# A change to a kernel

A Trainium2 kernel in Tile for eight cores. Each change is traced through the code before it is run; then its result is given, and at the end why.

## The inputs

From the reference program:

~~~python
D_MODEL = 1024
BATCH = 1
SEQ = 512
DEPTH = 1
DEC_BATCH = 1
DEC_SEQ = 1024
PAST_LEN = 128
D_MIX = D_MODEL
D_HYENA = D_MIX // 2
D_RET = D_MIX - D_HYENA
HYENA_ORDER = 2
N_RET_HEADS = 4
RET_HEAD_DIM = D_RET // N_RET_HEADS
RET_CHUNK = 128
D_FF = 2816
FILT_EMB = 33
FILT_BANDS = (FILT_EMB - 1) // 2
FILT_HIDDEN = 64
ROPE_BASE = 10000.0
NORM_EPS = 1e-6
HYENA_TARGET = 1e-2
FAST_DECAY_PCT = 0.3
SLOW_DECAY_PCT = 1.5
D_IN = (HYENA_ORDER + 1) * D_HYENA + 4 * D_RET
kernel_name = 'hybrid_hyena_retention_encoder'
~~~

The reference program's inputs, by name, type and shape, before any split over the cores:

~~~text
x_prompt: bfloat16 [1, 512, 1024]
x_sample: bfloat16 [1, 1024, 1024]
ffn1_pre_g: bfloat16 [1, 1024]
ffn1_w1: bfloat16 [1, 1024, 2816]
ffn1_w3: bfloat16 [1, 1024, 2816]
ffn1_w2: bfloat16 [1, 2816, 1024]
ffn1_post_g: bfloat16 [1, 1024]
mix_pre_g: bfloat16 [1, 1024]
w_in: bfloat16 [1, 1024, 3584]
short_w: bfloat16 [1, 3, 1536]
short_b: bfloat16 [1, 1536]
filt_w1: bfloat16 [1, 33, 64]
filt_b1: bfloat16 [1, 64]
filt_w2: bfloat16 [1, 64, 64]
filt_b2: bfloat16 [1, 64]
filt_w3: bfloat16 [1, 64, 64]
filt_b3: bfloat16 [1, 64]
filt_w4: bfloat16 [1, 64, 2048]
filt_freq: bfloat16 [1, 64]
hyena_bias: bfloat16 [1, 2, 512]
ret_log_decay_f: bfloat16 [1, 4]
ret_log_decay_b: bfloat16 [1, 4]
w_out: bfloat16 [1, 1024, 1024]
mix_post_g: bfloat16 [1, 1024]
ffn2_pre_g: bfloat16 [1, 1024]
ffn2_w1: bfloat16 [1, 1024, 2816]
ffn2_w3: bfloat16 [1, 1024, 2816]
ffn2_w2: bfloat16 [1, 2816, 1024]
ffn2_post_g: bfloat16 [1, 1024]
~~~

## The kernel

This version passes the check below. Parts that the changes do not touch are left out, as marked.

~~~python
import math
from contextlib import ExitStack
import ml_dtypes
import numpy as np
import concourse.bass as bass
import concourse.tile as tile
from concourse import mybir
from concourse.libnrt import ArmIdentity
from concourse.kernels.custom_comms.operand import get_peer_info
from concourse.kernels.custom_comms.mesh import (
    tile_mesh_allgather_device,
    tile_mesh_alltoall_device,
)
BF = mybir.dt.bfloat16
I32 = mybir.dt.int32
F32 = mybir.dt.float32
AF = mybir.ActivationFunctionType
OP = mybir.AluOpType
GROUPS = [list(range(8))]
EPS = 1e-6
D = 1024
FF = 2816
NFT = FF // 128
NT = 192
ALL8 = ("core_a", "core_b", "hbm")
MAGIC = 12582912.0
LNEXP = "natural_log_exp_and_others"
ACT = mybir.EngineType.Activation
def input_shard_spec():
    return {
        "x_prompt": (None, ALL8, None),
        "x_sample": (None, ALL8, None),
        "hyena_bias": (None, None, ALL8),
        "ret_log_decay_f": (None, ("core_a", "core_b")),
        "ret_log_decay_b": (None, ("core_a", "core_b")),
    }
def _bf(a):
    return np.ascontiguousarray(np.asarray(a, dtype=np.float32).astype(ml_dtypes.bfloat16))
def _f32(a):
    return np.ascontiguousarray(np.asarray(a, dtype=np.float32))
def _dft(L):
    H = L // 2
    n = np.arange(H) + 0.5
    m = {}
    for par, nm in ((0, "E"), (1, "O")):
# ... lines 46 to 50 left out
    T = H // 128
    def pack(ms):
        a = np.stack(ms)
        return a.reshape(4, T, 128, H).transpose(2, 0, 1, 3).reshape(128, 4 * T * H)
    return pack([m[o] for o in order]), pack([m[o].T for o in order])
def _tables():
# ... lines 57 to 71 left out
        be = (np.cos(phi) - np.sin(phi)).reshape(-1, 128)
# ... lines 73 to 78 left out
    for j in range(6):
        L = 1024 if j < 4 else 512
# ... lines 81 to 113 left out
def kernel(tc, ins, outs):
    nc = tc.nc
    pid = nc.partition_id()
    PE, V, S, G, SP = nc.tensor, nc.vector, nc.scalar, nc.gpsimd, nc.sync
# ... lines 118 to 120 left out
    with order, stack, nc.allow_non_contiguous_dma(reason="small vectors"):
        P = stack.enter_context(tc.sbuf_pool(name="persist", bufs=1))
        W = stack.enter_context(tc.sbuf_pool(name="wts", bufs=8))
        N = stack.enter_context(tc.sbuf_pool(name="norm", bufs=2))
# ... lines 125 to 127 left out
        def mmt(shape, dt=F32):
            return psM.tile(shape, dt, name="mm", tag="m")
        def flt(shape, dt=F32):
            return psS.tile(shape, dt, name="fl", tag="s")
        def acct(shape):
            return psA.tile(shape, F32, name="acc", tag="a")
        def sst(shape=(128, NT)):
            return psS.tile(list(shape), F32, name="ss", tag="s")
        def wt(shape):
            return W.tile(shape, BF, name="w", tag="w")
        xs = P.tile([128, D], BF, name="xs", tag="xs")
        xp = P.tile([64, D], BF, name="xp", tag="xp")
        mats = P.tile([128, 768], BF, name="mats")
        ident, anti, swp, ones, mean10, mean7 = (mats[:, i * 128 : (i + 1) * 128] for i in range(6))
        A = stack.enter_context(tc.sbuf_pool(name="act", bufs=4))
        class Ffn:
            def __init__(self, nm, wt):
                self.wt = wt
                self.w1 = ins[nm + "_w1"][0].rearrange("(k p) f -> p k f", p=128)
                self.w3 = ins[nm + "_w3"][0].rearrange("(k p) f -> p k f", p=128)
                self.w2 = ins[nm + "_w2"][0].rearrange("(f p) d -> p f d", p=128)
                self.xg = self.rs = None
                self.Y = [acct([128, 2, NT]) for _ in range(4)]
                self.pend = []
                self.w = {}
            def down(self):
                f, a, w2c, j = self.pend.pop(0)
                for dk in range(8):
                    PE.matmul(
                        self.Y[dk // 2][:, dk % 2, :],
                        w2c[:, j, dk * 128 : (dk + 1) * 128],
                        a[:],
                        start=(f == 0 and dk % 2 == 0),
                        stop=(f == NFT - 1),
                        skip_group_check=True,
                    )
            def load(self, c, part):
                if part == 0:
                    self.w[c] = [self.wt([128, 8, 256]), self.wt([128, 8, 256]), self.wt([128, 2, D])]
                if part < 2:
                    src = (self.w1, self.w3)[part][:, :, c * 256 : (c + 1) * 256]
                else:
                    src = self.w2[:, 2 * c : 2 * c + 2, :]
                SP.dma_start(out=self.w[c][part][:], in_=src)
            def chunk(self, c):
                if c not in self.w:
                    for part in range(3):
                        self.load(c, part)
                for j in range(2):
                    self.tile(c, j)
            def tile(self, c, j):
                w1c, w3c, w2c = self.w[c]
                ps = mmt([128, 2, NT])
                for i, w in enumerate((w1c, w3c)):
                    for k in range(8):
                        PE.matmul(ps[:, i, :], w[:, k, j * 128 : (j + 1) * 128], self.xg[:, k, :], start=(k == 0), stop=(k == 7))
                t1 = A.tile([128, NT], F32, name="t1", tag="t1")
                V.tensor_tensor(t1[:], ps[:, 0, :], self.rs[:], OP.mult)
                s = A.tile([128, NT], BF, name="s", tag="s")
                S.activation(s[:], t1[:], AF.Silu)
                a = A.tile([128, NT], BF, name="a", tag="a")
                V.tensor_tensor(a[:], ps[:, 1, :], s[:], OP.mult)
                self.pend.append((2 * c + j, a, w2c, j))
                if len(self.pend) > 2:
                    self.down()
            def finish(self):
                preload(self.pend[-1][1])
                for dk in range(8):
                    for f, a, w2c, j in self.pend:
                        PE.matmul(
                            self.Y[dk // 2][:, dk % 2, :],
                            w2c[:, j, dk * 128 : (dk + 1) * 128],
                            a[:],
                            start=False,
                            stop=(f == NFT - 1),
                            skip_group_check=True,
                        )
        gst0 = P.tile([8, 128], BF, name="gst0")
        gst = P.tile([40, 128], BF, name="gst")
        gst2 = P.tile([16, 128], BF, name="gst2")
        brow = P.tile([1, 192], BF, name="brow")
        ctab = P.tile([128, 486], F32, name="ctab")
        rot = ctab[:, 0:384].rearrange("p (a b) -> p a b", a=2)
        coef, misc, sel = ctab[:, 384:420], ctab[:, 420:422], ctab[:, 422:486]
        lgt = P.tile([128, 2], BF, name="lgt")
        hbr = P.tile([1, 2, 64], BF, name="hbr")
        wst = ExitStack()
        W1 = wst.enter_context(tc.sbuf_pool(name="wts1", bufs=13))
        Q = wst.enter_context(tc.sbuf_pool(name="filt", bufs=1))
        win = Q.tile([128, 12, 64], F32, name="win")
        zf = Q.tile([66, 2, 768], BF, name="zf", tag="gp")
        fw1 = Q.tile([66, 128], BF, name="fw1")
        fw2 = Q.tile([128, 128], BF, name="fw2")
        fw3 = Q.tile([128, 128], BF, name="fw3")
        fw4 = Q.tile([128, 2, 256], BF, name="fw4")
        def wt1(shape):
            return W1.tile(shape, BF, name="w1", tag="w1")
        names = ["ffn1_pre_g", "ffn1_post_g", "mix_pre_g", "mix_post_g", "ffn2_pre_g", "ffn2_post_g"]
        S.dma_start(out=mats[:, 0:128], in_=tab["mats"][:, 0:128])
        SP.dma_start(out=xs[:], in_=ins["x_sample"][0])
        SP.dma_start(out=xp[:], in_=ins["x_prompt"][0])
        S.dma_start(out=gst0[:], in_=ins[names[0]][0].rearrange("(a b) -> a b", b=128))
        S.dma_start(out=mats[:, 128:768], in_=tab["mats"][:, 128:768])
        for i, n in enumerate(names[1:]):
            G.dma_start(out=gst[8 * i : 8 * i + 8, :], in_=ins[n][0].rearrange("(a b) -> a b", b=128))
        epsb = P.tile([128, 1], F32, name="epsb")
        one1 = P.tile([128, 1], F32, name="one1")
        dum = P.tile([128, 1], F32, name="dum")
# ... lines 236 to 241 left out
        wz = P.tile([128, 512], BF, name="wz", tag="sq")
# ... lines 243 to 248 left out
        def later(out, in_):
            tiny.append((out, in_))
# ... lines 251 to 259 left out
        for t, n in ((fw2, "filt_w2"), (fw3, "filt_w3")):
            for h in range(2):
                later(t[h * 64 : h * 64 + 64, h * 64 : h * 64 + 64], ins[n][0])
        later(lgt[:, 0:1], ins["ret_log_decay_f"][0:1, 0:1].broadcast_to([128, 1]))
        later(lgt[:, 1:2], ins["ret_log_decay_b"][0:1, 0:1].broadcast_to([128, 1]))
        later(hbr[:], ins["hyena_bias"][:, :, :])
        for c in range(4):
# ... lines 267 to 274 left out
        G.dma_start(out=ctab[:], in_=tab["ctab"][bass.ds(pid, 1), :, :].rearrange("o p a -> (o p) a"))
        G.dma_start(out=win[:], in_=tab["win"][bass.ds(pid, 1), :, :].rearrange("o p (a b) -> (o p) a b", a=12))
# ... lines 277 to 283 left out
        xT = P.tile([128, 8, NT], F32, name="xT")
        idf = P.tile([128, 128], F32, name="idf")
        onef = P.tile([128, 128], F32, name="onef")
        G.memset(onef[:], 1.0)
        G.tensor_copy(idf[:], ident)
        gT = P.tile([128, 72], F32, name="gT")
# ... lines 290 to 292 left out
        def rstd_row(out, x, floor):
            l = N.tile([128, NT], F32, name="ln", tag="ln")
            S.activation(l[:], x, AF.Ln, bias=floor)
            S.activation(out, l[:], AF.Exp, scale=-0.5)
        def preload(like):
            with tc.manual_schedule(engines={ACT}):
                S.copy(dum[0 : like.shape[0], :], like[:, 0:1])
                S.preload_act_table_set(LNEXP)
        def tok_sums(ss, sq, k):
            PE.matmul(ss[:], mean10, sq[:, k, :], start=(k == 0), stop=(k == 7))
        def rms(ss, tagn):
            rs = P.tile([128, NT], F32, name="rs" + tagn)
            es = P.tile([128, NT], F32, name="es" + tagn)
            rstd_row(rs[:], ss, epsb[:])
            V.tensor_scalar(es[:], ss, EPS, EPS, OP.add, OP.mult)
            return rs, es
        def first_norm():
            xg = P.tile([128, 8, NT], BF, name="xg1", tag="xg")
            sq = P.tile([128, 8, NT], BF, name="sq1", tag="sq")
            ss = sst()
            for k in range(8):
                ps = psA.tile([128, NT], BF, name="tp", tag="a") if k % 2 else mmt([128, NT], BF)
                PE.transpose(ps[:, 0:128], xs[:, k * 128 : (k + 1) * 128], ident)
                PE.transpose(ps[:, 128:192], xp[:, k * 128 : (k + 1) * 128], ident[0:64, 0:64])
                V.tensor_scalar(xg[:, k, :], ps[:], gT[:, k : k + 1], None, OP.mult)
                S.activation(sq[:, k, :], ps[:], AF.Square)
                if k % 2 == 0:
                    V.tensor_copy(xT[:, k, :], ps[:])
                else:
                    S.copy(xT[:, k, :], ps[:])
                tok_sums(ss, sq, k)
            rs, es = rms(ss[:], "1")
            return xg, rs, es
        def prenorm(x, gcol, tagn):
            xg = P.tile([128, 8, NT], BF, name="xg" + tagn, tag="xg")
            sq = P.tile([128, 8, NT], BF, name="sq" + tagn, tag="sq")
            ss = sst()
            for k in range(8):
                S.activation(xg[:, k, :], x[:, k, :], AF.Copy, scale=gT[:, gcol + k : gcol + k + 1])
                if k in (0, 2, 4):
                    G.tensor_tensor(sq[:, k, :], x[:, k, :], x[:, k, :], OP.mult)
                else:
                    S.activation(sq[:, k, :], x[:, k, :], AF.Square)
                tok_sums(ss, sq, k)
            rs, es = rms(ss[:], tagn)
            return xg, rs, es
        def postnorm(Y, x, g, es, tagn):
            sq = P.tile([128, 8, NT], BF, name="sqp" + tagn, tag="sq")
            ss = sst()
            for b in range(4):
                o = sq[:, 2 * b : 2 * b + 2, :]
                S.activation(o, Y[b][:], AF.Square)
                for j in range(2):
                    k = 2 * b + j
                    tok_sums(ss, sq, k)
            sc = N.tile([128, NT], F32, name="sc", tag="sc")
            if es is not None:
                x2 = N.tile([128, NT], F32, name="x2", tag="x2")
                V.tensor_tensor(x2[:], ss[:], es, OP.add)
                rstd_row(sc[:], x2[:], 0.0)
            else:
                rstd_row(sc[:], ss[:], epsb[:])
            for k in range(8):
                t = N.tile([128, NT], F32, name="t", tag="t")
                V.scalar_tensor_tensor(t[:], Y[k // 2][:, k % 2, :], g[:, k : k + 1], sc[:], OP.mult, OP.mult)
                (V if k % 2 == 0 else G).tensor_tensor(x[:, k, :], x[:, k, :], t[:], OP.add)
        xg1, rs1, es1 = first_norm()
        ffn1.xg, ffn1.rs = xg1, rs1
        lg = P.tile([128, 2], F32, name="lg")
        g05 = P.tile([128, 16], F32, name="g05")
        frq = P.tile([128, 1], F32, name="frq")
        bfr = P.tile([128, 3], F32, name="bfr")
        dsc = P.tile([128, 9, 64], BF, name="dsc")
        TS = P.tile([128, 1920], BF, name="TS", tag="xs")
        TP = P.tile([64, 960], BF, name="TP", tag="xp")
        KT = P.tile([128, 2, 2, 12, 64], BF, name="KT")
        FW = P.tile([128, 10240], BF, name="FW")
        def fview(t, T):
            base, H = (0, 512) if T == 4 else (8192, 256)
            return t[:, base : base + 4 * T * H].rearrange("p (m t h) -> p m t h", m=4, t=T)
        sdg = [wt([128, 6, 256]) for _ in range(2)]
        def side():
# ... lines 375 to 389 left out
            for li, w in enumerate((fw1, fw2, fw3)):
                yield
                y = Q.tile([128, 768], F32, name="fy", tag="fy")
# ... lines 393 to 397 left out
                kk = Q.tile([128, 768], F32, name="fk", tag="fk")
# ... lines 399 to 401 left out
                hi = Q.tile([128, 768], BF, name="fhi", tag="fhi%d" % (li % 2))
                if li < 2:
                    S.activation(kk[:], y[:], AF.Sin, scale=two_pi)
                    lo = Q.tile([128, 768], BF, name="flo", tag="flo")
# ... lines 406 to 412 left out
            hw = Q.tile([128, 12, 4, 64], BF, name="hw", tag="hw")
            ab = Q.tile([128, 12, 256], BF, name="ab", tag="ab")
            for j in range(6):
# ... lines 416 to 419 left out
                for gr in range(2):
                    V.tensor_tensor(
                        hw[:, 2 * j + gr], ps[:, gr], win[:, 2 * j + gr, :].unsqueeze(1).broadcast_to([128, 4, 64]), OP.mult
                    )
                S.activation(ab[:, 2 * j : 2 * j + 2, :], hw[:, 2 * j : 2 * j + 2].rearrange("p a b c -> p a (b c)"), AF.Abs)
            for (j0, j1, sc) in ((0, 8, 1.0 / 4096), (8, 12, 1.0 / 2048)):
# ... lines 426 to 437 left out
                rn = Q.tile([128, 2], F32, name="rn", tag="rn")
                V.reciprocal(rn[:], ss[:])
                V.tensor_scalar(rn[:], rn[:], sc, None, OP.mult)
                dgr = Q.tile([128, 256], F32, name="dgr", tag="dgr")
# ... lines 442 to 445 left out
                rnw = Q.tile([128, 256], F32, name="rnw", tag="rnw")
                S.copy(rnw[:], rps[:])
                for jj in range(j0, j1, 2):
                    hj = hw[:, jj : jj + 2].rearrange("p a b c -> p a (b c)")
                    (G if jj % 4 else V).tensor_tensor(hj, hj, rnw[:].unsqueeze(1).broadcast_to([128, 2, 256]), OP.mult)
                row = hw[0:1, j0].rearrange("p (o d) c -> p o d c", d=2)
                V.scalar_tensor_tensor(row[:, :, 0, :], hbr[:], sc, row[:, :, 0, :], OP.mult, OP.add)
                V.memset(row[:, :, 1, :], 0.0)
            yield
            gp = Q.tile([128, 12, 2, 2, 64], BF, name="gp", tag="gp")
            hv = hw[:].rearrange("p j (o d) c -> p j o d c", d=2)
            V.tensor_tensor(gp[:, :, 0], hv[:, :, :, 0, :], hv[:, :, :, 1, :], OP.add)
            G.tensor_tensor(gp[:, :, 1], hv[:, :, :, 0, :], hv[:, :, :, 1, :], OP.subtract)
            gv = gp[:].rearrange("p (j g) a o c -> p j g (a o c)", g=2)
            sd = sdg
            V.tensor_tensor(sd[0][:], gv[:, :, 0, :], gv[:, :, 1, :], OP.add)
            G.tensor_tensor(sd[1][:], gv[:, :, 0, :], gv[:, :, 1, :], OP.subtract)
        steps = side()
        for c in range(11):
# ... lines 465 to 470 left out
            for j in range(2):
                ffn1.tile(c, j)
                if c >= 1:
                    next(steps, None)
        for _ in steps:
            pass
        ffn1.finish()
        postnorm(ffn1.Y, xT, g05[:, 0:8], es1[:], "1")
        xg2, rs2, es2 = prenorm(xT, 16, "2")
        for (T, j0, kt0) in ((4, 0, 0), (2, 4, 8)):
            fv = fview(FW, T)
            for eo in range(2):
                for kt in range(T):
# ... lines 484 to 494 left out
                    m = A.tile([128, 2, 192], F32, name="mk", tag="mk", bufs=2)
# ... lines 496 to 508 left out
        M = mst.enter_context(tc.sbuf_pool(name="mix", bufs=1, reuse_waits="tile"))
        IW = M.tile([128, 10240], BF, name="IW")
        win_ = ins["w_in"][0].rearrange("(k p) c -> p k c", p=128)
        sendH = M.tile([128, 8, 576], BF, name="sendH", tag="c1")
        recvH = M.tile([128, 8, 576], BF, name="recvH", tag="c2")
        rs2b = rs2[:].unsqueeze(1).broadcast_to([128, 2, NT])
        xst = ExitStack()
        WX = xst.enter_context(tc.sbuf_pool(name="wtsx", bufs=7, reuse_waits="tile"))
        def win_cols(c0):
            if 1536 <= c0 < 1536 + 7 * 256:
                w = WX.tile([128, 8, 256], BF, name="wx", tag="wx")
            else:
                w = wt([128, 8, 256])
            SP.dma_start(out=w[:], in_=win_[:, :, c0 : c0 + 256])
            return w
        def proj(w, j):
            ps = acct([128, NT])
            for k in range(8):
                PE.matmul(ps[:], w[:, k, j * 128 : (j + 1) * 128], xg2[:, k, :], start=(k == 0), stop=(k == 7))
            return ps
        hw_ = [win_cols(c * 256) for c in range(6)]
        for i in range(5):
            SP.dma_start(out=IW[:, i * 2048 : (i + 1) * 2048], in_=tab["dft_i"][:, i * 2048 : (i + 1) * 2048])
        rw = [win_cols(1536 + c * 256) for c in range(8)]
        for m in range(12):
            ps = proj(hw_[m // 2], m % 2)
            pr = m % 4
            V.tensor_tensor(
                sendH[:, 2 * pr : 2 * pr + 2, (m // 4) * NT : (m // 4 + 1) * NT],
                ps[:].unsqueeze(1).broadcast_to([128, 2, NT]),
                rs2b,
                OP.mult,
            )
        tile_mesh_alltoall_device(tc, recvH[:], sendH[:], replica_groups=GROUPS)
        nlb = A.tile([128, 1], F32, name="nlb", tag="nlb", bufs=1)
        V.tensor_scalar(nlb[:], lg[:, 1:2], -1.0, None, OP.mult)
        for (tl, np_, w, off, sh, col) in ((TS, 128, 960, 896, 64, 0), (TP, 64, 960, 448, 32, 1)):
            m = misc[0:np_, col : col + 1]
            bb = A.tile([128, 2], F32, name="bb", tag="bb%d" % col, bufs=1)
            V.tensor_scalar(bb[:, 0:1], lg[:, 0:1], misc[:, col : col + 1], None, OP.mult)
            V.tensor_scalar(bb[:, 1:2], nlb[:], misc[:, col : col + 1], None, OP.mult)
            a0, a1 = off - sh, off + np_
            for c0 in range(0, tl.shape[1], 960):
                io = W.tile([128, 1024], F32, name="io", tag="w")
                io = io[0:np_, 0:960]
                G.iota(io, [[1, 960]], base=c0 - off, channel_multiplier=-1, allow_small_or_imprecise_dtypes=True)
                e0, e1 = min(max(a0 - c0, 0), 960), min(max(a1 - c0, 0), 960)
                o = tl[:, c0 : c0 + 960]
                if e0 > 0:
                    S.activation(o[:, 0:e0], io[:, 0:e0], AF.Exp, scale=nlb[0:np_, :], bias=bb[0:np_, 1:2])
                if e1 < 960:
                    S.activation(o[:, e1:960], io[:, e1:960], AF.Exp, scale=lg[0:np_, 0:1], bias=bb[0:np_, 0:1])
                if e1 > e0:
                    d = A.tile([128, 2, 192], F32, name="dd", tag="mk", bufs=2)
                    d1, d2 = d[0:np_, 0, 0 : e1 - e0], d[0:np_, 1, 0 : e1 - e0]
                    V.tensor_scalar(d1, io[:, e0:e1], m, 0.0, OP.add, OP.max)
                    V.tensor_scalar(d2, io[:, e0:e1], m, 0.0, OP.add, OP.min)
                    V.tensor_scalar(d2, d2, nlb[0:np_, :], None, OP.mult)
                    V.scalar_tensor_tensor(d1, d1, lg[0:np_, 0:1], d2, OP.mult, OP.add)
                    S.activation(o[:, e0:e1], d1, AF.Exp)
        sendR = M.tile([128, 8, 640], BF, name="sendR", tag="c3")
        recvR = M.tile([128, 8, 640], BF, name="recvR")
        G.memset(sendR[64:128, :, 512:640], 0.0)
        rt = M.tile([128, 4, NT], F32, name="rt", tag="rt")
        V.tensor_tensor(rt[:, 0], rot[:, 0], rs2[:], OP.mult)
        V.tensor_tensor(rt[:, 1], rot[:, 1], rs2[:], OP.mult)
        for i in range(2):
            V.scalar_tensor_tensor(rt[:, 2 + i], rt[:, i], 128.0**-0.5, rs2[:], OP.mult, OP.mult)
        def rot_in(qk, h):
            ps = proj(rw[2 * qk + h // 2], h % 2)
            ab2 = A.tile([128, 2, NT], BF, name="rab", tag="rab", bufs=3)
            V.tensor_tensor(ab2[:], ps[:].unsqueeze(1).broadcast_to([128, 2, NT]), rt[:, 2 * qk : 2 * qk + 2], OP.mult)
            return ab2
        def rot_out(qk, h, ab2):
            ps2 = mmt([128, NT])
            PE.matmul(ps2[:], ident, ab2[:, 0], start=True, stop=False)
            PE.matmul(ps2[:], swp, ab2[:, 1], start=False, stop=True)
            if qk == 0:
                S.copy(sendR[:, 2 * h : 2 * h + 2, 0:64], ps2[:, 0:128].rearrange("p (a b) -> p a b", a=2))
                S.copy(sendR[:, 2 * h : 2 * h + 2, 64:96], ps2[:, 128:192].rearrange("p (a b) -> p a b", a=2))
            else:
                S.copy(sendR[:, 2 * h : 2 * h + 2, 192:384], ps2[:].unsqueeze(1).broadcast_to([128, 2, NT]))
        prev = None
        for qk in range(2):
            for h in range(4):
                cur = (qk, h, rot_in(qk, h))
                if prev:
                    rot_out(*prev)
                prev = cur
        rot_out(*prev)
        wv = rw[4:6]
        for (o, n, c0, np_) in ((0, 128, 384, 128), (128, 64, 512, 64)):
            ps = mmt([128, 512])
            for hh in range(2):
                for k in range(8):
                    PE.matmul(
                        ps[0:np_, hh * 256 : hh * 256 + 256], xg2[:, k, o : o + n], wv[hh][:, k, :], start=(k == 0), stop=(k == 7)
                    )
            for pr in range(2):
                S.copy(
                    sendR[0:np_].rearrange("p (h a) f -> p h a f", a=2)[:, :, pr, c0 : c0 + 128],
                    ps[0:np_, :].rearrange("p (h e) -> p h e", h=4),
                )
        for h in range(4):
            ps = proj(rw[6 + h // 2], h % 2)
            t1 = A.tile([128, NT], F32, name="t1", tag="t1")
            V.tensor_tensor(t1[:], ps[:], rs2[:], OP.mult)
            S.activation(sendR[:, 2 * h : 2 * h + 2, 96:160], t1[:, 0:128].rearrange("p (a b) -> p a b", a=2), AF.Silu)
            S.activation(sendR[:, 2 * h : 2 * h + 2, 160:192], t1[:, 128:192].rearrange("p (a b) -> p a b", a=2), AF.Silu)
        tile_mesh_alltoall_device(tc, recvR[:], sendR[:], replica_groups=GROUPS)
        wo = []
        wout = ins["w_out"][0].rearrange("(k p) d -> p k d", p=128)
        for i in range(4):
            w = wt([128, 2, D])
            SP.dma_start(out=w[:], in_=wout[:, 2 * i : 2 * i + 2, :])
            wo.append(w)
        xst.close()
        H = mst.enter_context(tc.sbuf_pool(name="hy", bufs=1, reuse_waits="tile"))
        uA = M.tile([128, 2, 3, 772], BF, name="uA", tag="c1")
# ... lines 628 to 638 left out
        Z = M.tile([128, 12, 192], BF, name="Z")
        sendY = M.tile([128, 8, NT], BF, name="sendY", tag="c3")
        recvY = M.tile([128, 8, NT], BF, name="recvY", tag="c2")
        sendO = M.tile([128, 8, 96], BF, name="sendO")
        recvO = M.tile([128, 8, 96], BF, name="recvO")
        def shortconv(T):
            u = uS if T == 4 else uP
            z0 = 0 if T == 4 else 8
            for ab_ in range(2):
                for i0 in range(0, T, 2):
                    ps = mmt([128, 2, 192])
                    for i in (i0, i0 + 1):
                        pv = ps[:, i - i0]
                        PE.matmul(pv, ones[0:1, :], brow[:], start=(i == i0), stop=False, skip_group_check=True)
                        for s in range(3):
                            b = i * 128 + (s if ab_ == 0 else 2 - s)
                            for i3 in range(3):
                                PE.matmul(
                                    pv[:, i3 * 64 : i3 * 64 + 64],
                                    u[:, ab_, i3, b : b + 128],
                                    dsc[:, 3 * i3 + s, :],
                                    start=False,
                                    stop=(s == 2),
                                    skip_group_check=True,
                                )
                    z = z0 + ab_ * T + i0
                    S.copy(Z[:, z : z + 2, :], ps[:])
                    yield
        def fold(T, a, b):
            sd = H.tile([128, 2, T, 64], BF, name="sd", tag="sdz%d" % T)
            V.tensor_tensor(sd[:, 0], a, b, OP.add)
            V.tensor_tensor(sd[:, 1], a, b, OP.subtract)
            return sd
        def hyena(T, sd):
            z0, kt0 = (0, 0) if T == 4 else (8, 8)
            fv, iv = fview(FW, T), fview(IW, T)
            psum = acct if T == 4 else flt
            for o in range(2):
                pk = []
                both = flt([128, 2, 2 * T, 64]) if T == 2 else None
                for pm in range(2):
                    ps = both[:, pm] if T == 2 else acct([128, 2 * T, 64])[:]
                    for eo in range(2):
                        for kt in range(T):
                            for nt in range(T):
                                PE.matmul(
                                    ps[:, eo * T + kt, :],
                                    fv[:, 2 * pm + eo, nt, kt * 128 : (kt + 1) * 128],
                                    sd[:, (eo + pm) % 2, nt, :],
                                    start=(nt == 0),
                                    stop=(nt == T - 1),
                                )
                    if T == 4:
                        b = H.tile([128, 2 * T, 64], BF, name="pm", tag="pm%d" % pm)
                        S.copy(b[:], ps)
                        pk.append(b[:])
                        yield
                if T == 2:
                    b = H.tile([128, 2, 2 * T, 64], BF, name="pmb", tag="pmb")
                    S.copy(b[:], both[:])
                    pk = [b[:, 0], b[:, 1]]
                    yield
                kr, ki = KT[:, 0, o, kt0 : kt0 + 2 * T, :], KT[:, 1, o, kt0 : kt0 + 2 * T, :]
                t = H.tile([128, 4, 2 * T, 64], BF, name="tk", tag="tk%d" % T, bufs=1)
                y = H.tile([128, 2, 2 * T, 64], BF, name="yk", tag="yk%d" % T, bufs=1)
# ... lines 704 to 728 left out
                e = H.tile([128, T, 64], BF, name="ev", tag="ev%d" % T)
                S.copy(e[:], ps[:, 0])
                yield
                yy = H.tile([128, 2, T, 64], BF, name="yy", tag="yy%d" % T)
                V.tensor_tensor(yy[:, 0], ps[:, 1], e[:], OP.add)
                V.scalar_tensor_tensor(yy[:, 1], ps[:, 1], -1.0, e[:], OP.mult, OP.add)
                yv = yy[:].rearrange("p a t c -> p (a t) c")
                gate = Z[:, z0 : z0 + 2 * T, 64 * (o + 1) : 64 * (o + 2)]
                if o == 0:
                    zz = H.tile([128, 2 * T, 64], BF, name="zz", tag="zz%d" % T)
                    V.tensor_tensor(zz[:], yv, gate, OP.mult)
                    sd = fold(T, zz[:, 0:T], zz[:, T : 2 * T])
                else:
                    zz = H.tile([128, 2 * T, 2, 64], BF, name="zd", tag="zd%d" % T, bufs=1)
                    for u in range(2):
                        V.tensor_tensor(zz[:, :, u, :], yv, gate, OP.mult)
                yield
            if T == 2:
                both = flt([128, 2, 2, 128])
            for ab_ in range(2):
                ps = acct([128, 4, 128])[:] if T == 4 else both[:, ab_]
                for i in range(T):
                    PE.matmul(
# ... lines 752 to 757 left out
                if T == 4:
                    S.copy(sendY[:, 4 * ab_ : 4 * ab_ + 4, 0:128], ps)
            if T == 2:
                S.copy(sendY[:, :, 128:192], both[:].rearrange("p a i (r t) -> p (a i r) t", r=2))
            yield
        class Ret:
            def __init__(self, T):
                big = T == 4
                self.n, self.kv = (64, 128) if big else (32, 64)
                self.q0, self.k0, self.v0 = (0, 192, 384) if big else (64, 320, 512)
                self.g0, self.c0 = (96, 0) if big else (160, 64)
                self.tab = TS if big else TP
                self.big = big
                self.sc, self.sm = {}, {}
                self.o = None
            def score(self, r):
                n, kv = self.n, self.kv
                ps = flt([kv, 8, n]) if not self.big and r % 2 else mmt([kv, 8, n])
                PE.matmul(ps[:], recvR[:, r, self.k0 : self.k0 + kv], recvR[:, :, self.q0 : self.q0 + n], start=True, stop=True)
                self.sc[r] = ps
            def mask(self, r):
                n, kv = self.n, self.kv
                sm = H.tile([kv, 8, n], BF, name="sm", tag="sm%d" % n, bufs=3)
                c0 = (7 - r) * kv
                m = self.tab[:, c0 : c0 + 8 * kv].rearrange("p (a b) -> p a b", b=kv)[:, :, 0:n]
                src = self.sc.pop(r)
                eng = V
                if r % 2:
                    eng = G
                    b = H.tile([kv, 8, n], BF, name="sb", tag="sb%d" % n, bufs=2)
                    S.copy(b[:], src[:])
                    src = b
                eng.tensor_tensor(sm[:], src[:], m, OP.mult)
                self.sm[r] = sm
            def out(self, r):
                if self.o is None:
                    self.o = mmt([128, 8 * self.n])
                PE.matmul(
                    self.o[:],
                    recvR[0 : self.kv, r, self.v0 : self.v0 + 128],
                    self.sm.pop(r)[:].rearrange("p a b -> p (a b)"),
                    start=(r == 0),
                    stop=(r == 7),
                )
            def square(self):
                n = self.n
                self.sq = H.tile([128, 8 * n], BF, name="rsq", tag="rsq%d" % n)
                S.activation(self.sq[:], self.o[:], AF.Square)
            def norm(self):
                n = self.n
                ss = flt([128, 8 * n])
                PE.matmul(ss[:], mean7, self.sq[:], start=True, stop=True)
                self.sd = rsd[:, 0:512] if self.big else rsd[:, 512:768]
                S.activation(self.sd, ss[:], AF.Ln, bias=epsb[:])
                S.activation(self.sd, self.sd, AF.Exp, scale=-0.5)
            def gate(self):
                n = self.n
                og = H.tile([128, 8 * n], BF, name="rog", tag="rog%d" % n)
                V.tensor_tensor(og[:], self.o[:], self.sd, OP.mult)
                V.tensor_tensor(
                    sendO[:, :, self.c0 : self.c0 + n],
                    og[:].rearrange("p (a b) -> p a b", a=8),
                    recvR[:, :, self.g0 : self.g0 + n],
                    OP.mult,
                )
        rsd = M.tile([128, 768], F32, name="rsd", tag="rt")
        yR = M.tile([128, 4, NT], BF, name="yR")
        yT = M.tile([128, 4, NT], BF, name="yT")
        with tc.manual_schedule(engines={mybir.EngineType.PE, mybir.EngineType.DVE, ACT}):
            first = lambda T, z: fold(T, Z[:, z : z + T, 0:64], Z[:, z + T : z + 2 * T, 0:64])
            for _ in shortconv(4):
                pass
            sc2 = shortconv(2)
            next(sc2)
            h4 = hyena(4, first(4, 0))
            preload(sendR[:, 0, 96:192])
            next(h4)
            next(h4)
            next(sc2)
            rS, rP = Ret(4), Ret(2)
            rS.score(0)
            rS.score(1)
            next(h4)
            next(h4)
            h2 = hyena(2, first(2, 8))
            do = {"4": lambda: next(h4), "2": lambda: next(h2)}
            plan = "m0 m1 4 2 o0 s2 o1 s3 m3 4 2 m2 4 4 2 o2 s4 o3 s5 m5 4 4 2 m4 4 2 o4 s6 o5 s7 m7 4 2 m6 4 2 o6 o7 2 2"
            for w in plan.split():
                if w in do:
                    do[w]()
                else:
                    {"s": rS.score, "m": rS.mask, "o": rS.out}[w[0]](int(w[1]))
            tile_mesh_alltoall_device(tc, recvY[:], sendY[:], replica_groups=GROUPS)
            rP.score(0)
            rP.score(1)
            rS.square()
            rP.mask(0)
            rP.mask(1)
            rP.score(2)
            rP.score(3)
            rP.mask(2)
            rP.mask(3)
            rS.norm()
            for r in range(0, 8, 2):
                rP.out(r)
                rP.out(r + 1)
                if r < 4:
                    for q in (r + 4, r + 5):
                        rP.score(q)
                        rP.mask(q)
                if r == 2:
                    rS.gate()
            rP.square()
            rP.norm()
            V.tensor_copy(yT[0:64], recvY[0:64].rearrange("p (k a) f -> p k a f", a=2)[:, :, 0, :])
            V.tensor_copy(yT[64:128], recvY[64:128].rearrange("p (k a) f -> p k a f", a=2)[:, :, 1, :])
            rP.gate()
            tile_mesh_alltoall_device(tc, recvO[:], sendO[:], replica_groups=GROUPS)
            ry = recvO[:].rearrange("p (h a) f -> p h a f", a=2)
            for (o, n, c0) in ((0, 64, 0), (64, 32, 128)):
                V.tensor_copy(yR[:, :, c0 : c0 + 2 * n].rearrange("p h (a b) -> p h a b", a=2), ry[:, :, :, o : o + n])
            Y2 = [acct([128, 2, NT]) for _ in range(4)]
            for k, dk in [(k, dk) for k in range(4) for dk in range(8)] + [(k, dk) for dk in range(8) for k in range(4, 8)]:
                PE.matmul(
                    Y2[dk // 2][:, dk % 2, :],
                    wo[k // 2][:, k % 2, dk * 128 : (dk + 1) * 128],
                    yT[:, k, :] if k < 4 else yR[:, k - 4, :],
                    start=(k == 0 and dk % 2 == 0),
                    stop=(k == 7),
                    skip_group_check=True,
                )
        mst.close()
        F = stack.enter_context(tc.sbuf_pool(name="fin", bufs=1, reuse_waits="tile"))
        postnorm(Y2, xT, gT[:, 24:32], None, "m")
        xg3, rs3, es3 = prenorm(xT, 32, "3")
        ffn2 = Ffn("ffn2", wt)
        ffn2.xg, ffn2.rs = xg3, rs3
        xts = F.tile([128, D], F32, name="xts")
        xtp = F.tile([64, D], F32, name="xtp")
        est = F.tile([128, 2], F32, name="est")
# ... lines 898 to 902 left out
        for c in range(11):
            ffn2.chunk(c)
            if c < 2:
# ... lines 906 to 910 left out
                for k in range(4):
                    PE.transpose(ps[:, k * 128 : (k + 1) * 128], xT[:, 4 * c + k, 128:192], idf[:])
                S.copy(xtp[:, c * 512 : (c + 1) * 512], ps[:])
        ffn2.finish()
        home = {(a.node_id_4, a.logical): a.pa for a in (ArmIdentity(k, n=512) for k in range(512))}
        sF = F.tile([128, D], BF, name="sF")
        pF = F.tile([64, D], BF, name="pF")
        oS = F.tile([128, 8, D], BF, name="oS")
        oP = F.tile([64, 8, D], BF, name="oP")
# ... lines 920 to 923 left out
        gY = P.tile([128, 8, NT], BF, name="gY", tag="xg")
        sqf = P.tile([128, 8, NT], BF, name="sqf", tag="sq")
# ... lines 926 to 935 left out
        scf = F.tile([128, 2], F32, name="scf")
        for i, n in ((0, 128), (1, 64)):
            V.tensor_tensor(scf[0:n, i : i + 1], ssf[0:n, i : i + 1], est[0:n, i : i + 1], OP.add)
            S.activation(scf[0:n, i : i + 1], scf[0:n, i : i + 1], AF.Ln)
            S.activation(scf[0:n, i : i + 1], scf[0:n, i : i + 1], AF.Exp, scale=-0.5)
        with tc.collective(replica_groups=GROUPS, shared_outs=[oS[:], oP[:]], sems=3) as cc:
            pieces = []
            for h in range(2):
# ... lines 944 to 954 left out
            for arm in tc.SwitchCoreId([mybir.EngineType.Pool], n=512):
                r = arm.logical % 8
                me = (arm.node_id_4, arm.logical)
                to = get_peer_info(arm.pa, home[(arm.node_id_4, arm.logical - r)])
                for i, (o, src, c0, c1) in enumerate(pieces):
                    cc.remote_dma(
                        o[:, r, c0:c1], src[:, c0:c1], remote_sem=cc.sems[i],
                        pid=to.peer_pid, routing_id=to.peer_routing_id, dma_engine_mask=to.peer_dma_mask,
                    )
                if r == 0:
                    inc = 0
                    for q in range(8):
                        src_pa = home[(arm.node_id_4, arm.logical + q)]
                        inc += get_peer_info(src_pa, arm.pa).peer_dma_mask.bit_count()
                    for i, (o, src, c0, c1) in enumerate(pieces):
                        cc.wait_inc(cc.sems[i], inc, acquire=[o[:, :, c0:c1]])
        ov = outs[1][0].rearrange("(r p) d -> p r d", p=128)
        for h in range(2):
# ... lines 973 to 975 left out
~~~

## The check

Each version is built for the chip and then run in the instruction-level simulator with its race detector on. The run must end, and the outputs must be finite and agree with the reference within bounds. A version can fail by a data race, a semaphore race, a deadlock, NaN or inf, wrong values, a read of memory that it has not written, or a refusal by the build. The simulator fills memory that was never written with NaN and refuses most reads of bytes that still belong to an earlier tile. Tile gives a tile its slot at its first write; tiles of one tag take their slots in the order in which the code first writes them, while other ready work may be reordered; a deadlock over slots is found when the kernel is built.

## Change 1, to the kernel above

~~~diff
--- before.py
+++ after.py
@@ -513,9 +513,9 @@
         recvH = M.tile([128, 8, 576], BF, name="recvH", tag="c2")
         rs2b = rs2[:].unsqueeze(1).broadcast_to([128, 2, NT])
         xst = ExitStack()
-        WX = xst.enter_context(tc.sbuf_pool(name="wtsx", bufs=7, reuse_waits="tile"))
+        WX = xst.enter_context(tc.sbuf_pool(name="wtsx", bufs=6, reuse_waits="tile"))
         def win_cols(c0):
-            if 1536 <= c0 < 1536 + 7 * 256:
+            if 1536 <= c0 < 1536 + 6 * 256:
                 w = WX.tile([128, 8, 256], BF, name="wx", tag="wx")
             else:
                 w = wt([128, 8, 256])
@@ -566,9 +566,9 @@
                     V.tensor_scalar(d2, d2, nlb[0:np_, :], None, OP.mult)
                     V.scalar_tensor_tensor(d1, d1, lg[0:np_, 0:1], d2, OP.mult, OP.add)
                     S.activation(o[:, e0:e1], d1, AF.Exp)
-        sendR = M.tile([128, 8, 640], BF, name="sendR", tag="c3")
-        recvR = M.tile([128, 8, 640], BF, name="recvR")
-        G.memset(sendR[64:128, :, 512:640], 0.0)
+        sendR = M.tile([128, 8, 544], BF, name="sendR", tag="c3")
+        recvR = M.tile([128, 8, 544], BF, name="recvR")
+        G.memset(sendR[64:128, :, 416:544], 0.0)
         rt = M.tile([128, 4, NT], F32, name="rt", tag="rt")
         V.tensor_tensor(rt[:, 0], rot[:, 0], rs2[:], OP.mult)
         V.tensor_tensor(rt[:, 1], rot[:, 1], rs2[:], OP.mult)
@@ -587,7 +587,7 @@
                 S.copy(sendR[:, 2 * h : 2 * h + 2, 0:64], ps2[:, 0:128].rearrange("p (a b) -> p a b", a=2))
                 S.copy(sendR[:, 2 * h : 2 * h + 2, 64:96], ps2[:, 128:192].rearrange("p (a b) -> p a b", a=2))
             else:
-                S.copy(sendR[:, 2 * h : 2 * h + 2, 192:384], ps2[:].unsqueeze(1).broadcast_to([128, 2, NT]))
+                S.copy(sendR[:, 2 * h : 2 * h + 2, 96:288], ps2[:].unsqueeze(1).broadcast_to([128, 2, NT]))
         prev = None
         for qk in range(2):
             for h in range(4):
@@ -597,7 +597,7 @@
                 prev = cur
         rot_out(*prev)
         wv = rw[4:6]
-        for (o, n, c0, np_) in ((0, 128, 384, 128), (128, 64, 512, 64)):
+        for (o, n, c0, np_) in ((0, 128, 288, 128), (128, 64, 416, 64)):
             ps = mmt([128, 512])
             for hh in range(2):
                 for k in range(8):
@@ -609,12 +609,6 @@
                     sendR[0:np_].rearrange("p (h a) f -> p h a f", a=2)[:, :, pr, c0 : c0 + 128],
                     ps[0:np_, :].rearrange("p (h e) -> p h e", h=4),
                 )
-        for h in range(4):
-            ps = proj(rw[6 + h // 2], h % 2)
-            t1 = A.tile([128, NT], F32, name="t1", tag="t1")
-            V.tensor_tensor(t1[:], ps[:], rs2[:], OP.mult)
-            S.activation(sendR[:, 2 * h : 2 * h + 2, 96:160], t1[:, 0:128].rearrange("p (a b) -> p a b", a=2), AF.Silu)
-            S.activation(sendR[:, 2 * h : 2 * h + 2, 160:192], t1[:, 128:192].rearrange("p (a b) -> p a b", a=2), AF.Silu)
         tile_mesh_alltoall_device(tc, recvR[:], sendR[:], replica_groups=GROUPS)
         wo = []
         wout = ins["w_out"][0].rearrange("(k p) d -> p k d", p=128)
@@ -764,8 +758,8 @@
             def __init__(self, T):
                 big = T == 4
                 self.n, self.kv = (64, 128) if big else (32, 64)
-                self.q0, self.k0, self.v0 = (0, 192, 384) if big else (64, 320, 512)
-                self.g0, self.c0 = (96, 0) if big else (160, 64)
+                self.q0, self.k0, self.v0 = (0, 96, 288) if big else (64, 224, 416)
+                self.c0 = 0 if big else 64
                 self.tab = TS if big else TP
                 self.big = big
                 self.sc, self.sm = {}, {}
@@ -777,7 +771,7 @@
                 self.sc[r] = ps
             def mask(self, r):
                 n, kv = self.n, self.kv
-                sm = H.tile([kv, 8, n], BF, name="sm", tag="sm%d" % n, bufs=3)
+                sm = H.tile([kv, 8, n], BF, name="sm", tag="sm%d" % n, bufs=4)
                 c0 = (7 - r) * kv
                 m = self.tab[:, c0 : c0 + 8 * kv].rearrange("p (a b) -> p a b", b=kv)[:, :, 0:n]
                 src = self.sc.pop(r)
@@ -812,72 +806,47 @@
                 S.activation(self.sd, self.sd, AF.Exp, scale=-0.5)
             def gate(self):
                 n = self.n
-                og = H.tile([128, 8 * n], BF, name="rog", tag="rog%d" % n)
-                V.tensor_tensor(og[:], self.o[:], self.sd, OP.mult)
                 V.tensor_tensor(
                     sendO[:, :, self.c0 : self.c0 + n],
-                    og[:].rearrange("p (a b) -> p a b", a=8),
-                    recvR[:, :, self.g0 : self.g0 + n],
+                    self.o[:].rearrange("p (a b) -> p a b", a=8),
+                    self.sd.rearrange("p (a b) -> p a b", a=8),
                     OP.mult,
                 )
+        sil = H.tile([128, 4, NT], BF, name="sil")
+        def out_gate(h):
+            ps = proj(rw[6 + h // 2], h % 2)
+            t1 = A.tile([128, NT], F32, name="t1", tag="t1")
+            V.tensor_tensor(t1[:], ps[:], rs2[:], OP.mult)
+            S.activation(sil[:, h, :], t1[:], AF.Silu)
         rsd = M.tile([128, 768], F32, name="rsd", tag="rt")
         yR = M.tile([128, 4, NT], BF, name="yR")
         yT = M.tile([128, 4, NT], BF, name="yT")
         with tc.manual_schedule(engines={mybir.EngineType.PE, mybir.EngineType.DVE, ACT}):
             first = lambda T, z: fold(T, Z[:, z : z + T, 0:64], Z[:, z + T : z + 2 * T, 0:64])
+            S.copy(dum[0:64, :], sendR[0:64, 7, 416:417])
+            S.preload_act_table(AF.Silu)
             for _ in shortconv(4):
                 pass
             sc2 = shortconv(2)
             next(sc2)
             h4 = hyena(4, first(4, 0))
-            preload(sendR[:, 0, 96:192])
-            next(h4)
-            next(h4)
-            next(sc2)
             rS, rP = Ret(4), Ret(2)
-            rS.score(0)
-            rS.score(1)
-            next(h4)
-            next(h4)
-            h2 = hyena(2, first(2, 8))
-            do = {"4": lambda: next(h4), "2": lambda: next(h2)}
-            plan = "m0 m1 4 2 o0 s2 o1 s3 m3 4 2 m2 4 4 2 o2 s4 o3 s5 m5 4 4 2 m4 4 2 o4 s6 o5 s7 m7 4 2 m6 4 2 o6 o7 2 2"
-            for w in plan.split():
-                if w in do:
-                    do[w]()
-                else:
-                    {"s": rS.score, "m": rS.mask, "o": rS.out}[w[0]](int(w[1]))
-            tile_mesh_alltoall_device(tc, recvY[:], sendY[:], replica_groups=GROUPS)
-            rP.score(0)
-            rP.score(1)
-            rS.square()
-            rP.mask(0)
-            rP.mask(1)
-            rP.score(2)
-            rP.score(3)
-            rP.mask(2)
-            rP.mask(3)
-            rS.norm()
-            for r in range(0, 8, 2):
-                rP.out(r)
-                rP.out(r + 1)
-                if r < 4:
-                    for q in (r + 4, r + 5):
-                        rP.score(q)
-                        rP.mask(q)
-                if r == 2:
-                    rS.gate()
-            rP.square()
-            rP.norm()
-            V.tensor_copy(yT[0:64], recvY[0:64].rearrange("p (k a) f -> p k a f", a=2)[:, :, 0, :])
-            V.tensor_copy(yT[64:128], recvY[64:128].rearrange("p (k a) f -> p k a f", a=2)[:, :, 1, :])
-            rP.gate()
-            tile_mesh_alltoall_device(tc, recvO[:], sendO[:], replica_groups=GROUPS)
-            ry = recvO[:].rearrange("p (h a) f -> p h a f", a=2)
-            for (o, n, c0) in ((0, 64, 0), (64, 32, 128)):
-                V.tensor_copy(yR[:, :, c0 : c0 + 2 * n].rearrange("p h (a b) -> p h a b", a=2), ry[:, :, :, o : o + n])
-            Y2 = [acct([128, 2, NT]) for _ in range(4)]
-            for k, dk in [(k, dk) for k in range(4) for dk in range(8)] + [(k, dk) for dk in range(8) for k in range(4, 8)]:
+            ch = {4: h4}
+            def start2():
+                ch[2] = hyena(2, first(2, 8))
+            def put_gate(h):
+                out_gate(h)
+                if h == 3:
+                    preload(sil[:, 3, :])
+            def send():
+                tile_mesh_alltoall_device(tc, recvY[:], sendY[:], replica_groups=GROUPS)
+            def take():
+                for a in range(2):
+                    V.tensor_copy(yT[64 * a : 64 * a + 64], recvY[64 * a : 64 * a + 64].rearrange("p (k a) f -> p k a f", a=2)[:, :, a, :])
+            Y2 = []
+            def w_out(k, dk):
+                if not Y2:
+                    Y2.extend(acct([128, 2, NT]) for _ in range(4))
                 PE.matmul(
                     Y2[dk // 2][:, dk % 2, :],
                     wo[k // 2][:, k % 2, dk * 128 : (dk + 1) * 128],
@@ -886,6 +855,31 @@
                     stop=(k == 7),
                     skip_group_check=True,
                 )
+            do = {
+                "4": lambda: next(h4), "2": lambda: next(ch[2]), "c2": lambda: next(sc2), "f2": start2,
+                "send": send, "take": take,
+                "sq": rS.square, "nm": rS.norm, "gt": rS.gate, "SQ": rP.square, "NM": rP.norm, "GT": rP.gate,
+            }
+            on = {
+                "s": rS.score, "m": rS.mask, "o": rS.out, "S": rP.score, "M": rP.mask, "O": rP.out,
+                "g": put_gate, "w": lambda k: [w_out(k, dk) for dk in range(8)],
+            }
+            plan = (
+                "4 4 g0 c2 4 4 f2 4 2 g1 s0 s1 m1 4 2 m0 4 2 4 4 2 4 g2 2 4 2 2 g3 s2 s3 o0 o1 m3 4 4 2 m2 2 send "
+                "s4 s5 m5 m4 o2 o3 s6 s7 m7 m6 o4 o5 S0 S1 M1 M0 o6 o7 sq S2 S3 M3 M2 O0 O1 nm S4 S5 M5 M4 "
+                "take w0 O2 O3 S6 S7 M7 M6 gt w1 O4 O5 w2 O6 O7 SQ w3 NM GT"
+            )
+            for w in plan.split():
+                do[w]() if w in do else on[w[0]](int(w[1]))
+            tile_mesh_alltoall_device(tc, recvO[:], sendO[:], replica_groups=GROUPS)
+            ry = recvO[:].rearrange("p (h a) f -> p h a f", a=2)
+            for (o, n, c0) in ((0, 64, 0), (64, 32, 128)):
+                yv = yR[:, :, c0 : c0 + 2 * n].rearrange("p h (a b) -> p h a b", a=2)
+                gv = sil[:, :, c0 : c0 + 2 * n].rearrange("p h (a b) -> p h a b", a=2)
+                V.tensor_tensor(yv, ry[:, :, :, o : o + n], gv, OP.mult)
+            for dk in range(8):
+                for k in range(4, 8):
+                    w_out(k, dk)
         mst.close()
         F = stack.enter_context(tc.sbuf_pool(name="fin", bufs=1, reuse_waits="tile"))
         postnorm(Y2, xT, gT[:, 24:32], None, "m")
~~~

### Trace

1. Hunks in order.
 - WX `bufs` 7→6, `win_cols` bound 7→6: `rw[6]` moves to pool W, tag "w".
 - sendR/recvR 640→544 columns, memset columns 416:544; k moves to 96:288, v to 288:416 and 416:544.
 - The Silu gate loop before the second alltoall is removed.
 - Ret offsets change, `g0` goes, tag "sm" gets 4 bufs, "rog" goes, `gate` becomes one op on `self.o` (PSUM) and `self.sd`.
 - New tile `sil` in H, new `out_gate` using `proj` (PSUM tag "a").
 - The manual block is replaced by a `plan` string; `S.preload_act_table(AF.Silu)` is new; `yR` is now a product with `sil`.

2. Pool W. `win_cols(3072)` for c=6 fails `c0 < 3072`, so `rw[6]` and `rw[7]` call `wt`. First writes of tag "w" from here: hw_ 6, rw 2, io 3, wo 4. hw_ plus rw is 8, equal to `bufs=8`; the two `sdg` tiles before them are read in the KT section, which is emitted earlier. Can the later tiles get slots while `rw[6]`, `rw[7]` live on to g3? The six hw_ tiles end with the sendH loop, leaving six slots for three io tiles, which end with the TS/TP tables, and then four wo tiles. Live set at most 2+3+4 even with io kept, and io readers are all emitted before wo; 2+4 = 6 fits. Should a wo tile take rw[6]'s old slot, its DMA waits for g1 on PE, which needs nothing later from SP. Closed.

3. `rw[6]`, `rw[7]` are read after `xst.close()`. Pool W is on `stack`, not `xst`, so they outlive it. `rw[0..5]` in WX are last read by the v matmuls (`wv = rw[4:6]`), emitted before the close. `xg2` keeps its bytes until `prenorm(xT, 32, "3")` writes tag "xg"; `rs2` has its own tag.

4. Space. M loses 2×8×96×2 = 3072 bytes. H gains `sil` 1536, "sm64" 1024 and "sm32" 512, and loses "rog" 1024+512: net +1536. WX loses 4096. No peak grows.

5. Columns of sendR. q: 0:64 and 64:96; k: `96:288`; v: c0 288 on 128 partitions, c0 416 on 64 partitions, with rows 64:128 of 416:544 zeroed. These are contiguous to 544 for all eight destinations (h 0..3, two each). Reads: big (0, 96, 288) with kv 128 covers k 96:224; small (64, 224, 416) with kv 64 covers k 224:288. Every sent byte is written, and every read names the right field.

6. Gate meaning. Formerly destination 2h+a received gate tokens of half a, and its product returned to the source. Now `recvO[:, 2h+a]` holds head h, half a without the gate. `ry[:, :, :, o:o+n]` is (p, h, a, n); `gv` is `sil[:, h, c0 + a*n + b]`, the same token index as `yR`. For prompt, c0 = 128, n = 32, ending at 192. The norm over `mean7` was taken before the gate in both versions. The product matches up to one more bf16 rounding.

7. Operands. `gate` reads one PSUM operand and one SBUF operand; the Trainium skill's PSUM page forbids only two PSUM tensor inputs, so this is legal. `rsd[:, 0:512]` splits into 8×64 and `512:768` into 8×32. The `yR` product has two SBUF inputs, both from partition 0, so no quadrant difference. The odd masks on G read `b` in SBUF.

8. Generator counts. The old plan makes 4 + 9 = 13 calls of h4 and 9 of h2. The new plan: 4s are 2, 2, 1, 1, 1, 2, 1, 1, 2 = 13; 2s are 9. `shortconv(2)` yields twice: `next(sc2)` and c2. f2 follows c2, so `first(2, 8)` folds written Z. Both generators sit at their final yield before `send`, so both parts of sendY are written. Part of `hyena` is left out; the equal counts do not depend on it.

9. Do PSUM slots deadlock under fixed PE, DVE and ACT order? Bank counts are in left-out lines, but `ffn1.Y` needs four of tag "a", and the old plan held s2, s3 and o together, so tag "m" needs three; eight banks leave one for "s". Tag "m" in the new plan: s0 s1, then m1 m0, then s2 s3 o0: three. s4 s5 come after m3 m2; s6 s7 after m5 m4. At S0 the live ones are o and S0. At O0: `rS.o`, `rP.o`, with S2 already masked by M2. S4 is the third, masked by M4 before S6; `gt` then frees `rS.o`. Never four.

10. Tag "s": all nine h2 steps end before S1. S1–M1, S3–M3, nm, S5–M5, S7–M7, NM each have their reader emitted before the next allocation. For nm the reader is the Ln activation in `norm`. One bank is enough.

11. Tag "a": each g takes one bank read at once by the `t1` multiply. h4 has one inverse bank pending over a yield, the final two are copied in their step. Y2's four are first written at w0, after g3 and all of h4. In each Y2 bank dk even with k=0 starts and clears; dk odd overwrites cleared columns; later k add. w0 runs dk 0..7 first, so the order holds.

12. Tag "sm64": m1 m0 m3, with o0 o1 before m3; m2; m5 m4 make m3, m2, m5, m4 live: four of four. o2 o3 precede m7 m6. "sm32": M1 M0 M3 M2 before O0: four. M5 M4 after O0 O1, M7 M6 after O2 O3. It exactly fits. "sb" pairs are drained by the G multiply, which depends on nothing later.

13. Removed reads: the sendR read in `preload` becomes `sendR[0:64, 7, 416:417]`, written by the pr=1 copy at c0 416. sendY shares tag "c3" and is first written at h4's end, after that read and the alltoall's read in code order. `take` reads recvY after `send`; w0 follows `take`. `sil[:, 3, :]` is written by g3 before its preload and before `yv`. Could V in `take` wait on something behind it? The exchange needs sendY, finished earlier on every core. Closed.

14. `S.preload_act_table(AF.Silu)` is a name not seen in the printed kernel, beside `preload_act_table_set`. No printed line shows it missing. The Silu activations lie between it and the LNEXP preload after g3, with only copies around them; `sq` and Ln/Exp come later. The skill says the back end places a load before each activation that needs one, so values do not hang on it.

15. Weighing: no fault follows from the printed lines. The riskiest new access is the late read of `rw[6]` and `rw[7]`, closed by `w = wt([128, 8, 256])` on a pool that outlives `xst`; the tightest count is "sm" with `bufs=4`. Residual doubt lies in the new preload name and the left-out hyena lines. The forecast is a pass.

Verdict before the run: it passes the check (chance of passing: 86 in 100).

### Result

The version passed the check.

## Why change 1 passed

A near version deadlocked:

~~~text
concourse.bass_interp.DeadlockException: Deadlock detected!
Tile w_2840 (needed by I-2843, InstDMACopy from kernel.py::171) is waiting for a slot of tag 'w' (without tag= or offset=, a tile's tag is its name) of pool 'wts' (bufs=8); all of that tag's slots are held by w_1823, w_1825, w_1827, w_1829, w_2775, w_2776, w_2777, w_2839.
Tile sm_2578 (needed by I-2579, InstTensorTensor from kernel.py::784) is waiting for a slot of tag 'sm32' of pool 'hy' (bufs=3); all of that tag's slots are held by sm_2557, sm_2561, sm_2574.
If the tiles on a line above must be live at the same time, raise bufs= for their tag or give some of them another tag.
[cut]
~~~

From that version to this one:

~~~diff
--- before.py
+++ after.py
@@ -772,5 +772,5 @@
             def mask(self, r):
                 n, kv = self.n, self.kv
-                sm = H.tile([kv, 8, n], BF, name="sm", tag="sm%d" % n, bufs=3)
+                sm = H.tile([kv, 8, n], BF, name="sm", tag="sm%d" % n, bufs=4)
                 c0 = (7 - r) * kv
                 m = self.tab[:, c0 : c0 + 8 * kv].rearrange("p (a b) -> p a b", b=kv)[:, :, 0:n]
~~~

It could most easily have broken at the slots for masked scores. In the plan, with the steps between left out, `M1 M0 M3 M2 O0 O1`: four "sm32" tiles are written before `O0` or `O1` reads one; `M5 M4` and `M7 M6` also make four live. The new `bufs=4` line covers four.

The near version differs only in `bufs=3`. Its message shows `sm_2578` waiting for tag "sm32", held by `sm_2557`, `sm_2561` and `sm_2574`: by the ids and the plan order M4, held by M3, M2 and M5. The waiting load of `w_2840` is likely downstream: the eight holders look like four `wo` tiles and four `ffn2` tiles.

The rule, from the code and the message: a tile keeps its slot until its last access, for the masked scores their last reader. With as many slots as the code makes tiles of that tag live at once, no first write has to wait for a reader written after it; with fewer, a write does, and the wait may close into a deadlock, as here.

What kept `O2` from freeing a slot is in the plan, `M4 take w0 O2`: on PE `O2` stands behind `w0`, which reads the `yT` that `take` writes on `V`, and `take` stands behind M4. "sm64" also reaches four live tiles in that order (m3, m2, m5, m4), yet M1 and M0 lie beyond that point and got slots. `O2` differs from `o2` in standing behind `w0`. A PSUM slot is not a visible link: neither of the two printed waits is for tag "m". The kernel before the change also wrote four "sm32" tiles, `rP.mask(0)` to `rP.mask(3)`, before `rP.out(0)`, with `bufs=3`, and passed. There no step like `take` and `w0` stands between a mask and the `out` that frees a slot for it.

On a chip. No chip run of this version is shown, and a pass in the simulator leaves that open.

The trace in hindsight. Step 12 decided it: it ran "sm64" and "sm32" through the plan and found four live of four; for "sm32" that is the count on which the near version failed. Recounted: 13 and 9 generator calls, 3072, 1536 and 4096 bytes, and at most three live tiles of tag "m" all hold. One statement is false: step 6 allows for one more bf16 rounding, but both versions round the normed output, the Silu and their product to bf16 once each (`og`, `sendR` and `sendO` before; `sendO`, `sil` and `yR` now). It does not touch the verdict.

Step 2 left the `ffn2` tiles out of its list for tag "w" and rested on left-out readers of `sdg`; steps 8 and 9 on left-out `hyena` lines and pool sizes; step 14 on the unprinted name `preload_act_table`. The pass settles, for the checker only, that this name builds and that the PSUM slots suffice.

To carry over. When a hand-ordered plan moves consumers later than several producers of one tag, count the tiles of that tag live at once over the whole plan and compare the largest count with `bufs`, for each shape that uses the plan. A count above `bufs` is a warning and not yet a proof of deadlock, as the kernel before the change shows.
